# A change to a kernel

A Trainium2 kernel in Tile. Each change is traced through the code before it is run; then its result is given, and at the end why.

## The inputs

From the reference program:

~~~python
D_MODEL = 1024
BATCH = 1
SEQ = 512
DEPTH = 2
CHUNK = 64
N_MIXERS = 2
N_SB_LAYERS = (DEPTH + 1) // 2
N_RG_LAYERS = DEPTH // 2
SB_HEADS = 16
SB_HEAD_DIM = D_MODEL // SB_HEADS
Q_BLOCK = 128
RG_WIDTH = D_MODEL
RG_BLOCKS = 16
RG_BLOCK_DIM = RG_WIDTH // RG_BLOCKS
RG_CONV = 4
RG_C = 8.0
D_FF = 4 * D_MODEL
EPS = 1e-6
kernel_name = 'hybrid_stickbreak_rglru_encoder'
_drawn_inputs = setup_inputs
def setup_inputs(seed: int = 0) -> dict:
    key = jax.random.key(seed)
    ks = jax.random.split(key, 20)
    f32 = jnp.float32
    res_scale = (2.0 * DEPTH) ** -0.5
    x = jax.random.normal(ks[0], (BATCH, SEQ, D_MODEL), f32)
    norm_mix = 1.0 + 0.02 * jax.random.normal(ks[1], (DEPTH, D_MODEL), f32)
    norm_mlp = 1.0 + 0.02 * jax.random.normal(ks[2], (DEPTH, D_MODEL), f32)
    mlp_w1 = jax.random.normal(ks[3], (DEPTH, D_MODEL, D_FF), f32) * D_MODEL ** -0.5
    mlp_w2 = jax.random.normal(ks[4], (DEPTH, D_FF, D_MODEL), f32) * (D_FF ** -0.5 * res_scale)
    sb_w_qkv = jax.random.normal(ks[5], (N_SB_LAYERS, D_MODEL, 3 * D_MODEL), f32) * D_MODEL ** -0.5
    sb_w_o = jax.random.normal(ks[6], (N_SB_LAYERS, D_MODEL, D_MODEL), f32) * (D_MODEL ** -0.5 * res_scale)
    rg_w_in = jax.random.normal(ks[7], (N_RG_LAYERS, D_MODEL, 2 * RG_WIDTH), f32) * D_MODEL ** -0.5
    rg_conv_w = jax.random.normal(ks[8], (N_RG_LAYERS, RG_CONV, RG_WIDTH), f32) * RG_CONV ** -0.5
    rg_conv_b = 0.01 * jax.random.normal(ks[9], (N_RG_LAYERS, RG_WIDTH), f32)
    rg_w_a = jax.random.normal(ks[10], (N_RG_LAYERS, RG_BLOCKS, RG_BLOCK_DIM, RG_BLOCK_DIM), f32) * RG_BLOCK_DIM ** -0.5
    rg_b_a = 0.01 * jax.random.normal(ks[11], (N_RG_LAYERS, RG_WIDTH), f32)
    rg_w_x = jax.random.normal(ks[12], (N_RG_LAYERS, RG_BLOCKS, RG_BLOCK_DIM, RG_BLOCK_DIM), f32) * RG_BLOCK_DIM ** -0.5
    rg_b_x = 0.01 * jax.random.normal(ks[13], (N_RG_LAYERS, RG_WIDTH), f32)
    u = jax.random.uniform(ks[14], (N_RG_LAYERS, RG_WIDTH), f32, 0.9, 0.999)
    s = u ** (1.0 / RG_C)
    rg_lambda = jnp.log(s) - jnp.log1p(-s)
    rg_w_o = jax.random.normal(ks[15], (N_RG_LAYERS, RG_WIDTH, D_MODEL), f32) * (RG_WIDTH ** -0.5 * res_scale)
    norm_final = 1.0 + 0.02 * jax.random.normal(ks[16], (D_MODEL,), f32)
    return {'x': x, 'norm_mix': norm_mix, 'norm_mlp': norm_mlp, 'mlp_w1': mlp_w1, 'mlp_w2': mlp_w2,
            'sb_w_qkv': sb_w_qkv, 'sb_w_o': sb_w_o, 'rg_w_in': rg_w_in, 'rg_conv_w': rg_conv_w,
            'rg_conv_b': rg_conv_b, 'rg_w_a': rg_w_a, 'rg_b_a': rg_b_a, 'rg_w_x': rg_w_x,
            'rg_b_x': rg_b_x, 'rg_lambda': rg_lambda, 'rg_w_o': rg_w_o, 'norm_final': norm_final}
def setup_inputs(seed=0):
    import zlib
    import numpy as np
    out = dict(_drawn_inputs(seed))
    spreads = {}
    factors = {'norm_mix': 4.687,
     'norm_mlp': 3.514,
     'rg_conv_b': 13.136,
     'rg_b_a': 64.0,
     'rg_b_x': 51.19,
     'norm_final': 8.1}
    for name, (base, spread) in spreads.items():
        noise = np.random.default_rng([zlib.crc32(name.encode()), seed]).standard_normal(out[name].shape)
        drawn = base * np.exp(spread * noise) if base else spread * noise
        out[name] = __import__('jax').numpy.asarray(drawn.astype(out[name].dtype))
    for name, factor in factors.items():
        out[name] = (out[name] * factor).astype(out[name].dtype)
    return out
~~~

## The kernel

This version passes the check below. Parts that the changes do not touch are left out, as marked.

~~~python
from contextlib import ExitStack, nullcontext
from itertools import chain, count, islice
import numpy as np
import concourse.bass as bass
import concourse.tile as tile
from concourse import mybir
from concourse.masks import make_identity
from concourse._compat import with_exitstack
F32 = mybir.dt.float32
F32R = mybir.dt.float32r
AF = mybir.ActivationFunctionType
ALU = mybir.AluOpType
PSUM = bass.MemoryType.PSUM
P = 128
S = 512
D = 1024
C = D // P
# ... lines 18 to 30 left out
CUT = 2
# ... lines 32 to 36 left out
SUMS = 5
# ... lines 38 to 56 left out
):
    nc = tc.nc
    V, A, G, PE = nc.vector, nc.scalar, nc.gpsimd, nc.tensor
    const = ctx.enter_context(tc.tile_pool(name="const", bufs=1))
    wpool = ctx.enter_context(tc.tile_pool(name="wpool", bufs=4))
    work = ctx.enter_context(tc.tile_pool(name="work", bufs=2))
    psum = ctx.enter_context(tc.tile_pool(name="psum", bufs=2, space=PSUM))
    TAGS = ("acc", "acc", "t", "t", "o", "o")
    turn = [0]
    def bank(tag=None):
        if tag is None:
            tag = TAGS[turn[0] % len(TAGS)]
            turn[0] += 1
        return psum.tile([P, S], F32, tag=tag, name=f"ps_{tag}")
    def f(ap):
        return ap.bitcast(F32)
# ... lines 73 to 82 left out
    A.activation(work.tile([P, 1], F32, tag="rt", name="early"), eps_t, AF.Sqrt)
# ... lines 84 to 95 left out
        A.activation(r, ps, AF.Sqrt, bias=eps_t, scale=1.0 / D)
        V.reciprocal(r, r)
        return r
    class Squares:
        def __init__(self):
            self.acc = work.tile([P, S], F32, tag="ssq", name="ssq", bufs=1)
            self.begun = False
        def chunk(self, c, xc, last=None, pool=None, e=V):
# ... lines 104 to 127 left out
    def slab_parts(src, cuts):
        raw = wpool.tile([P, C, P], F32, tag="raw", name="raw", bufs=3)
        wh = wpool.tile([P, C, P], F32R, tag="wh", name="wh")
        wl = wpool.tile([P, C, P], F32R, tag="wl", name="wl")
# ... lines 132 to 134 left out
        def part(i):
            k = slice(*cuts[i : i + 2])
            A.copy(wh[:, k, :], raw[:, k, :])
            V.tensor_tensor(wl[:, k, :], raw[:, k, :], f(wh[:, k, :]), ALU.subtract)
# ... lines 139 to 142 left out
    def slab(src, cut=1, ks=range(C)):
        raws = rawpools[next(loads) % len(rawpools)]
        raw = raws.tile([P, C, P], F32, tag="raw", name="raw", bufs=3 if raws is wpool else 1)
# ... lines 146 to 148 left out
        wh = pool.tile([P, C, P], F32R, tag="wh", name="wh")
        wl = pool.tile([P, C, P], F32R, tag="wl", name="wl")
# ... lines 151 to 160 left out
    def three(ps, ah, al, wh, wl, start, stop):
        PE.matmul(ps, wh, ah, start=start, stop=False)
        PE.matmul(ps, wl, ah, start=False, stop=False)
        PE.matmul(ps, wh, al, start=False, stop=stop)
    def dense(src, ah, al, tag=None, halves=None, ks=range(C), ps=None):
        wh, wl = halves or slab(src, ks=ks)
        ps = bank(tag) if ps is None else ps
# ... lines 168 to 170 left out
    def beside(ws, ah, al, pss, at, ks=range(C)):
# ... lines 172 to 182 left out
    def softplus():
        ab, pp, den, s1, s2, pl, _, _ = lams.values()
# ... lines 185 to 207 left out
    NB = S // P
# ... lines 209 to 215 left out
    with ExitStack() as actx:
        hp = actx.enter_context(tc.tile_pool(name="hp", bufs=2))
        sp = actx.enter_context(tc.tile_pool(name="sp", bufs=1))
        later = sp.tile([P, S], F32, tag="later", name="later")
# ... lines 220 to 276 left out
        def qk_steps(i, pair, then, halves=None, tag="acc"):
# ... lines 278 to 288 left out
        for _ in range(WARM):
# ... lines 290 to 293 left out
        first = [bank("acc") for _ in range(2)]
        sums = work.tile([P, S], F32, tag="ssq", name="ssq", bufs=1)
# ... lines 296 to 353 left out
        def v_steps(m, tags=("acc",) * NB):
            if m:
                ws = [slab(w_v[m, i], CUT) for i in range(2)]
            else:
                ws = [u[:2] for u in parts[4:]]
# ... lines 359 to 362 left out
            ws = [[t.rearrange("p (k two) f -> p k (two f)", two=2) for t in u] for u in ws]
# ... lines 364 to 409 left out
        class Spread:
            def __init__(self, tiles, k0):
                self.tiles = [t.rearrange("p (k f) -> p k f", f=P) for t in tiles]
                self.k0 = k0
# ... lines 414 to 416 left out
        def late_slab(c, k0, tags):
            raw = wpool.tile([P, C, P], F32, tag="raw", name="raw", bufs=3)
# ... lines 419 to 428 left out
        turns = [0]
        def score_steps(pair):
            for j in range(2):
                for qb in range(NB):
# ... lines 433 to 438 left out
                    keep = home_tile("keep", 4, "keep")
# ... lines 440 to 463 left out
        def low():
            pair, o = lows.pop()
            V.tensor_tensor(bl[:, pair, :], o, f(bh[:, pair, :]), ALU.subtract)
        def value_steps(pair):
            po, ready, left = {}, {}, {}
            o = None
            def turn(j, kb):
# ... lines 471 to 489 left out
            def times(j, kb):
                nonlocal o
                if o is None:
                    o = home_tile("osum", 1, "osum")
                if kb == 0:
                    po[j] = bank("o")
                mh, ml, q0 = ready[j, kb]
                vt = v[pair // 2, kb][:, pair % 2 * 2 + j, :]
                PE.matmul(po[j][:, q0:], vt, mh, start=kb == 0, stop=False)
                PE.matmul(po[j][:, q0:], vt, ml, start=False, stop=kb == NB - 1)
                if kb == NB - 1:
                    tmp = hp.tile([HD, S], F32, tag="otmp", name="otmp", bufs=1)
                    A.copy(tmp, po[j][HD:, :])
                    V.tensor_tensor(o[half[j], :], po[j][:HD, :], tmp, ALU.add)
            order = [(j, kb) for j in range(2) for kb in range(NB)]
# ... lines 505 to 553 left out
        steps = chain(*(g for g, _ in fill))
        n_fill = sum(n for _, n in fill)
        due = sorted(
            (start + i * span / n, x, i)
            for x, (gen, n, start, span) in enumerate(chains) for i in range(n)
        )
        done = 0
        for i in range(n_fill):
# ... lines 562 to 566 left out
            if i == LATE:
# ... lines 568 to 570 left out
                for c in early:
                    G.tensor_tensor(x[c], x[c], early[c], ALU.add)
            next(steps)
            if i in (SUMS, BROAD):
                next(inv)
            if i == LATE // 2:
                soft.send(marks["keep"])
            while done < len(due) and due[done][0] < i + 1:
                next(chains[due[done][1]][0])
                done += 1
        for _, x, _ in due[done:]:
            next(chains[x][0])
        for gen in (steps, *(c[0] for c in chains)):
            assert next(gen, None) is None
        for c in range(C - 1):
            for _ in so_more(c, C - 1):
# ... lines 587 to 589 left out
        x.append(home_tile(*HOMES[7], "x"))
        nc.sync.dma_start(out=x[7], in_=xT[:, 7, :])
    def add_x(c, ps):
        V.tensor_tensor(x[c], x[c], ps, ALU.add)
    def residual(srcs, gname, begun={}, ready={}):
        for c in range(C):
            add_x(c, begun[c][0] if c in begun else dense(srcs[c], bh, bl, halves=ready.get(c)))
            halves(gname, c, x[c])
    residual(w_so, "mlp0", so, so_next)
# ... lines 599 to 604 stand in the diff
            "P5": (5, "b11", "b12", "V", 3, False),
            "P6": (3, "b11", "b22", "X", 1, True),
            "P3": (4, "b22", None, "V", 1, False),
            "P7": (6, "b12", "b22", "X", 3, True),
            "P2": (1, "b21", None, "W", 0, False),
            "P4": (2, "b11", "b21", "X", 2, False),
        }
        SOURCES = {"b11": (0, 0), "b12": (0, 1), "b21": (1, 0), "b22": (1, 1)}
# ... lines 613 to 618 stand in the diff
            ]
            self.begun, self.a = set(), {}
            self.turns = count()
            self.blocks = ExitStack()
            self.bp = self.blocks.enter_context(tc.tile_pool(name=f"blocks{layer}", bufs=2))
            self.u, self.lows, self.s3, self.slots = {}, {}, [], None
            self.s41 = self.bp.tile([P, C // 2, S], F32R, tag="s41", name="s41", bufs=1)
        def y(self, t, h):
            return self.c[t // 2 * 2 + h][:, t % 2, :]
        def bank(self):
            tag = self.BANKS[next(self.turns) % 8]
            return bank("acc" if tag == "a" else tag)
        def u_tile(self, p):
            if p not in self.u:
# ... lines 633 to 639 stand in the diff
                ws = [slab(w_m1[self.layer, i]) for i in range(2)]
                beside(ws, xgh, xgl, self.first, {})
            if self.first:
                ps = self.first.pop(0)
            else:
                ps = dense(w_m1[self.layer, c], xgh, xgl, ps=self.bank())
            p, i, a = c // 4, c % 4 // 2, c % 2
            t = self.u_tile(p)[:, i, 1:3, :] if a else self.u_tile(p)[:, i, 0:4:3, :]
            A.activation(t, ps.rearrange("p (h n) -> p h n", h=2), AF.Relu)
            self.square(t)
        def places(self, p):
            if p not in self.a:
                if p == 0:
                    self.a[p] = [
                        t.rearrange("p c s -> p (c s)")[:, : 14 * HS].rearrange(
# ... lines 655 to 658 left out
                else:
                    self.a[p] = [
                        self.bp.tile([P, 2, BLOCKS, HS], F32R, tag=t, name=t, bufs=1)
                        for t in ("sh", "sl")
                    ]
            return self.a[p]
# ... lines 665 to 679 stand in the diff
                c, ts = ((k, lo), (C // 2 + k, lo), (C // 2 + k, hi))[block]
                return xgh[:, c, ts], xgl[:, c, ts]
            if block == 3:
                return self.s2(k), self.lows[k][:, lo]
            if block == 6:
                return xgh[:, k, hi], self.lows[k][:, hi]
            ts = lo if block == 4 else hi
            return self.s41[:, k, ts], self.lows[C // 2 + k][:, ts]
        def s2(self, k):
            return (bh, bl)[k // 2][:, C - 1, k % 2 * HS : (k % 2 + 1) * HS]
        def sums_of_x(self, k):
            lo, hi = slice(0, HS), slice(HS, S)
# ... lines 692 to 700 stand in the diff
            V.tensor_tensor(v[:, lo], u[:, lo], v[:, lo], ALU.add)
        def low(self, c):
            n = len(self.lows)
            if n == 0:
                t = self.mp.tile([P, S], F32R, tag="low", name="low", bufs=1)
            else:
                tag, bufs = HOMES[0] if n % 2 else HOMES[C // 2]
                t = home.tile([P, S], F32R, tag=tag, name="low", bufs=bufs)
            self.lows[c] = t
            return t
        def halves_of_sums(self, k):
            lo, hi = slice(0, HS), slice(HS, S)
            u, v = x[k], x[C // 2 + k]
            if k % 2 == 0:
                self.s3.append(work.tile([P, S], F32R, tag="r", name="s3"))
            s3 = self.s3[-1][:, hi if k % 2 else lo]
            low = self.low(k)
            A.copy(self.s2(k), u[:, lo])
            V.tensor_tensor(low[:, lo], u[:, lo], f(self.s2(k)), ALU.subtract)
            A.copy(s3, u[:, hi])
            V.tensor_tensor(low[:, hi], u[:, hi], f(s3), ALU.subtract)
            low = self.low(C // 2 + k)
            A.copy(self.s41[:, k, :], v)
            V.tensor_tensor(low, v, f(self.s41[:, k, :]), ALU.subtract)
        def replace(self):
            for i, t in enumerate(self.s3):
                A.copy(xgh[:, 2 * i : 2 * i + 2, HS:], f(t).rearrange("p (k n) -> p k n", k=2))
        def slots_of(self, p):
            if p == 0:
                u = self.u_tile(p)
                return [u[:, :, j, :] for j in range(4)]
            tags = ("sq", "sq", "r", "r")
            return [
                work.tile([P, S], F32, tag=t, name="u").rearrange("p (i n) -> p i n", i=2) for t in tags
# ... lines 735 to 796 stand in the diff
        }
        FROM_UP = {
            (0, "b11"): (0, "b11"), (0, "b12"): (0, "b12"), (1, "b11"): (0, "b22"),
            (1, "b12"): (1, "b22"), (0, "b22"): (1, "b12"), (1, "b22"): (1, "b11"),
        }
        def units(self, sources, come_from):
            if self.slots is None:
                self.slots = {at: i for i, at in enumerate(come_from)}
            else:
                self.slots = {at: self.slots[old] for at, old in come_from.items()}
            return [{"src": src} for src in sources]
        def load(self, units, *ats):
            for g, tag in ats:
                t = self.bp.tile([P, 2, S], F32, tag=f"b{self.slots[g, tag]}", name=tag, bufs=1)
                nc.sync.dma_start(out=t.rearrange("p j n -> p (j n)"), in_=units[g]["src"](tag))
                units[g][tag] = t
        def from_up(self, q4):
            return self.units(
                [
                    lambda tag, p=p: w_up[self.layer, q4 - 1, p, *self.SOURCES[tag]].rearrange(
                        "p k n -> p (k n)"
                    )
                    for p in range(2)
                ],
                self.FROM_DOWN,
            )
        def from_down(self, q4):
            return self.units(
                [
                    lambda tag, g=g: w_dn[self.layer, q4, g, *self.SOURCES[tag]].rearrange(
                        "p j n -> p (j n)"
                    )
                    for g in range(2)
                ],
                self.FROM_UP,
            )
        def operand(self, raw, high=None, low=None):
            pool = wpools[next(slabs) % len(wpools)]
            wh = pool.tile([P, C, P], F32R, tag="wh", name="wh")
# ... lines 836 to 861 stand in the diff
            wh, wl = w
            for jj in range(2):
                h, l = (t[:, jj, block, ts] for t in self.a[g])
                first, last = new and g == jj == 0, g == jj == 1
                for n, (m, y) in enumerate(((h, wh), (h, wl), (l, wh))):
                    PE.matmul(
                        ps, m, y[:, jj, cols], start=first and n == 0,
                        stop=last and n == 2, skip_group_check=not new,
                    )
        def collect(self, name, i, ps, cols=slice(0, S)):
            out, less = self.PRODUCTS[name][4:]
            y = self.c[out][:, i, cols]
# ... lines 874 to 928 stand in the diff
                if c % 2:
# ... lines 930 to 935 stand in the diff
                if c in range(1, 5):
                    for n in range(2 * c - 2, 2 * c):
                        with tc.issue_after(self.squares.ins):
                            self.sq.chunk(n, x[n], e=V)
# ... lines 940 to 972 stand in the diff
        dram = mctx.enter_context(tc.tile_pool(name="dram", bufs=1, space=bass.MemoryType.DRAM))
        away = dram.tile([P, C, S], F32, tag="away", name="away")
        squares = Squares()
        last = {}
        def feature(c, tag):
            pt = bank(tag)
            for t in range(NB):
                PE.transpose(
                    pt[:, t * P : (t + 1) * P], mlp.y(t, c // 4)[:, c % 4 * P : (c % 4 + 1) * P],
# ... lines 982 to 984 left out
            last["low"] = halves("mix1", c, x[c])
        def end(ws, xs):
            for i in range(2):
                for g in range(2):
                    mlp.times("P4", g, i, ws[g], xs[i], False)
                mlp.collect("P4", i, xs[i])
                if i == 0:
                    for c in range(4, C):
                        feature(c, "zzoo"[c - 4])
                        squares.chunk(c, x[c], e=G)
        def between(c):
            nc.sync.dma_start(out=away[:, c, :], in_=x[c])
            if c == C - 1:
                soft.send(mlp.ready)
        def back():
            for c in range(C):
# ... lines 1001 to 1007 stand in the diff
            {
                1: lambda: [feature(c, "z") for c in range(2)],
                2: lambda: [feature(c, "o") for c in range(2, 4)],
            },
            (*range(4, C), *range(4)),
        )
        behind[0] = last["low"].ins
        third = slab(w_in[C + 2])
        behind[0] = None
        sq = squares
        with tc.tile_pool(name="squares", bufs=4) as pool:
            for c in range(4):
                sq.chunk(c, x[c], last["low"], pool)
# ... lines 1021 to 1024 left out
    with ExitStack() as rctx:
# ... lines 1026 to 1028 left out
        for i in range(2):
            t = rp1.tile([P, 2, P], F32, tag=f"graw{i}", name=f"graw{i}")
            G.memset(t, 0.0)
            graws.append(t)
        def gate_weights(c):
            raw = graws[c % 2]
            for j in range(2):
                a = slice(j * HD, (j + 1) * HD)
                nc.sync.dma_start(out=raw[a, :, a], in_=w_gate[a, c])
            wh = rp2.tile([P, 2, P], F32R, tag="gh", name="gh", bufs=3)
            wl = rp2.tile([P, 2, P], F32R, tag="gl", name="gl", bufs=3)
            A.copy(wh, raw)
            V.tensor_tensor(wl, raw, f(wh), ALU.subtract)
# ... lines 1042 to 1045 left out
        def after(act):
            return tc.issue_after(act.ins) if act is not None else nullcontext()
        xc, aa, om, z, hs, gin, gw = ({} for _ in range(7))
        TURNS = ["acc", "acc", "t", "t", "o", *("acc", "acc", "t", "t") * 3]
        turns = [0, 0]
        first = [*begin]
# ... lines 1052 to 1054 left out
        def dense_in(i):
            adding[0] = turns[0] >= 6
            if r is None:
                first.append(bank("t"))
                beside([third], xgh, xgl, first[2:], {4: norm})
# ... lines 1060 to 1064 left out
        def conv(c):
# ... lines 1066 to 1082 left out
            high = A.copy(xch, x0)
            low = V.tensor_tensor(xcl, x0, f(xch), ALU.subtract)
# ... lines 1085 to 1158 left out
    with ExitStack() as mctx:
        lp = mctx.enter_context(tc.tile_pool(name="last", bufs=1))
        mlp = Mlp(mctx, 1)
        def between(c):
# ... lines 1163 to 1165 left out
            for h in range(2):
                pt = mlp.bank()
                for i in range(4):
                    PE.transpose(
                        pt[:, i * P : (i + 1) * P], x[4 * h + i][:, t * P : (t + 1) * P], ident
                    )
                A.copy(mlp.y(t, h), pt)
                mlp.begun.add((t // 2 * 2 + h, t % 2))
        gb = []
        def factors():
            for h in range(2):
                gb.append(home_tile(*HOMES[h], "gb"))
# ... lines 1178 to 1180 left out
        A.activation(lp.tile([P, 1], F32, tag="rt", name="early"), eps_t, AF.Sqrt)
        ss = lp.tile([P, NB, 3], F32, tag="ss", name="ss")
        bias = lp.tile([P, NB], F32, tag="bias", name="bias")
        def square(t, h, i, cols=slice(0, S), end=False):
            junk = work.tile([P, S], F32, tag="sq", name="junk")
            A.activation(
                junk[:, cols], mlp.y(t, h)[:, cols], AF.Square, accum_out=ss[:, t, i : i + 1]
            )
            if not end:
                A.activation(
                    bias[:, t : t + 1], ss[:, t, i : i + 1], AF.Identity,
                    bias=bias[:, t : t + 1] if i else eps_t, scale=1.0 / D,
                )
        def scaled(t, h, cols=slice(0, S)):
            y = mlp.y(t, h)[:, cols]
            G.tensor_tensor(y, y, gb[h][:, cols], ALU.mult)
        def finish(t, h, i, cut=None, last=None):
            ts = slice(t * P, (t + 1) * P)
            rt = work.tile([P, 1], F32, tag="rt", name="rt")
            A.activation(rt, ss[:, t, i : i + 1], AF.Sqrt, bias=bias[:, t : t + 1], scale=1.0 / D)
            V.reciprocal(rt, rt)
            done, y = mlp.y(t, 1 - h), mlp.y(t, h)
            A.activation(done, done, AF.Copy, scale=rt)
            nc.sync.dma_start(out=out[ts, (1 - h) * S : (2 - h) * S], in_=done)
            with tc.issue_after(last.ins) if last else nullcontext():
                V.scalar_tensor_tensor(
                    y[:, cut:], y[:, cut:], rt, gb[h][:, cut:],
                    ALU.mult, ALU.mult,
                )
            if cut:
                V.tensor_scalar(y[:, :cut], y[:, :cut], rt, None, ALU.mult)
            nc.sync.dma_start(out=out[ts, h * S : (h + 1) * S], in_=y)
        def end(ws, xs):
            for t in range(2):
# ... lines 1215 to 1221 stand in the diff
            for g in range(2):
                mlp.times("P4", g, 0, ws[g], xs[0], False)
            mlp.collect("P4", 0, xs[0])
            square(2, 0, 1, end=True)
            finish(2, 0, 1)
            mlp.collect("P4", 1, xs[1])
            for i in range(2):
                cols = slice(i * HS, (i + 1) * HS)
                ps = mlp.bank()[:, :HS]
                for g in range(2):
                    mlp.times("P4", g, 1, ws[g], ps, True, cols)
                mlp.collect("P4", 1, ps, cols)
                square(3, 0, 1 + i, cols, end=i == 1)
                if i == 0:
# ... lines 1236 to 1242 stand in the diff
    ("mix0", C), ("mix1", C), ("mlp0", C), ("mlp1", C), ("conv", 4 * C),
    ("conv_b", C), ("b_a", C), ("b_x", C), ("lam", C),
):
    COLS[_name] = (_n, _w)
    _n += _w
# ... lines 1248 to 1253 left out
def kernel(**inputs):
# ... lines 1255 to 1287 left out
    args = [
        nc.dram_tensor(f"in_{k}", a.shape, mybir.dt.from_np(a.dtype), kind="ExternalInput").ap()
        for k, a in arrays.items()
    ]
    args.append(nc.dram_tensor("out_0", (S, D), F32, kind="ExternalOutput").ap())
# ... lines 1293 to 1296 left out
~~~

## The check

Each version is built for the chip and then run in the instruction-level simulator with its race detector on. The run must end, and the outputs must be finite and agree with the reference within bounds. A version can fail by a data race, a semaphore race, a deadlock, NaN or inf, wrong values, a read of memory that it has not written, or a refusal by the build. The simulator fills memory that was never written with NaN and refuses most reads of bytes that still belong to an earlier tile. Tile gives a tile its slot at its first write; tiles of one tag take their slots in the order in which the code first writes them, while other ready work may be reordered; a deadlock over slots is found when the kernel is built.

## Change 1, to the kernel above

~~~diff
--- before.py
+++ after.py
@@ -599,6 +599,19 @@
     NQ = DFF // D
     HS = S // 2
     BLOCKS = 7
+    class Ordered:
+        def __init__(self, e):
+            self.e, self.on, self.prev = e, False, None
+        def __getattr__(self, name):
+            def do(*args, **kwargs):
+                with tc.issue_after(self.prev.ins) if self.prev else nullcontext():
+                    ins = getattr(self.e, name)(*args, **kwargs)
+                if self.on:
+                    self.prev = ins
+                return ins
+            return do
+        def turn(self, on):
+            self.on, self.prev = on, None
     class Mlp:
         PRODUCTS = {
             "P1": (0, "b11", None, "X", 0, False),
@@ -613,6 +626,7 @@
         BANKS = "oottaazz"
         def __init__(self, ctx, layer):
             self.layer, self.sq, self.first = layer, Squares(), None
+            self.V, self.A = Ordered(V), Ordered(A)
             self.mp = ctx.enter_context(tc.tile_pool(name=f"mlp{layer}", bufs=2))
             self.c = [
                 self.mp.tile([P, 2, S], F32, tag=f"c{i}", name=f"c{i}", bufs=1) for i in range(4)
@@ -633,7 +647,7 @@
                 self.u[p] = self.mp.tile([P, 2, 4, HS], F32, tag="u", name="u", bufs=1)
             return self.u[p]
         def square(self, t):
-            self.squares = A.activation(t, t, AF.Square)
+            self.squares = self.A.activation(t, t, AF.Square)
         def squared(self, c):
             if self.first is None:
                 self.first = [self.bank() for _ in range(2)]
@@ -665,15 +679,15 @@
         def split(self, p, i, of, to):
             h, l = (t[:, i, to, :] for t in self.places(p))
             u = self.u[p][:, i, of, :]
-            self.high = A.copy(h, u)
-            self.ready = V.tensor_tensor(l, u, f(h), ALU.subtract)
+            self.high = self.A.copy(h, u)
+            self.ready = self.V.tensor_tensor(l, u, f(h), ALU.subtract)
         SUMS = (
             (2, 3, 2, ALU.subtract), (3, 0, 3, ALU.subtract), (0, 2, 0, ALU.subtract), (1, 0, 1, ALU.add),
         )
         def sums(self, p, i):
             u = self.u[p]
             for out, x, y, op in self.SUMS:
-                self.last_sum = V.tensor_tensor(u[:, i, out, :], u[:, i, x, :], u[:, i, y, :], op)
+                self.last_sum = self.V.tensor_tensor(u[:, i, out, :], u[:, i, x, :], u[:, i, y, :], op)
         def xa(self, block, k):
             lo, hi = slice(0, HS), slice(HS, S)
             if block in (0, 1, 2):
@@ -692,9 +706,9 @@
             u, v = x[k], x[C // 2 + k]
             for c in (k, C // 2 + k):
                 g = col(f"mlp{self.layer}")[:, c : c + 1]
-                with tc.issue_after(self.high.ins):
+                with tc.issue_after(self.cut_high.ins):
                     A.activation(x[c], x[c], AF.Identity, scale=g)
-            with tc.issue_after(self.ready.ins):
+            with tc.issue_after(self.cut.ins):
                 V.tensor_tensor(v[:, hi], u[:, hi], v[:, hi], ALU.subtract)
             V.tensor_tensor(u[:, hi], u[:, lo], u[:, hi], ALU.subtract)
             V.tensor_tensor(u[:, lo], v[:, hi], u[:, lo], ALU.subtract)
@@ -735,62 +749,22 @@
             ]
         def split_slot(self, p, t, to):
             h, l = (a[:, :, to, :] for a in self.places(p))
-            self.high = A.copy(h, t)
-            self.ready = V.tensor_tensor(l, t, f(h), ALU.subtract)
-        def up(self, q4, p, unit, far):
-            us = self.slots_of(p)
-            banks = {}
-            for name in ("P1", "P5", "P6", "P3", "P7", "P2", "P4"):
-                w = [t.rearrange("p j n -> p (j n)") for t in self.block(unit, name, far)]
-                w = [t.rearrange("p (k n) -> p k n", n=2 * P) for t in w]
-                block, _, _, to, *_ = self.PRODUCTS[name]
-                new = to not in banks
-                if new:
-                    banks[to] = self.bank()
-                ps = banks[to]
-                for i in range(2):
-                    for k in range(C // 2):
-                        h, l = self.xa(block, k)
-                        wh, wl = (t[:, k, i * P : (i + 1) * P] for t in w)
-                        for n, (m, y) in enumerate(((wh, h), (wl, h), (wh, l))):
-                            PE.matmul(
-                                ps[:, i * HS : (i + 1) * HS], m, y,
-                                start=new and i == k == n == 0,
-                                stop=i == 1 and k == C // 2 - 1 and n == 2,
-                                skip_group_check=not new,
-                            )
-                three = ps.rearrange("p (i n) -> p i n", i=2)
-                with tc.high_priority():
-                    wait = {"P1": 0, "P6": 1, "P5": 2, "P7": 3}.get(name)
-                    if wait is not None:
-                        A.copy(us[wait], three)
-                    done, x, y, op = {
-                        "P3": (1, three, us[1], ALU.subtract),
-                        "P7": (2, us[2], us[3], ALU.subtract),
-                        "P2": (0, us[0], three, ALU.add),
-                        "P4": (3, three, None, None),
-                    }.get(name, (None,) * 4)
-                    if done is None:
-                        continue
-                    t = us[done]
-                    if op:
-                        V.tensor_tensor(t, x, y, op)
-                    A.activation(t, t if op else three, AF.Relu)
-                    self.square(t)
-                    if p and name != "P4":
-                        self.split_slot(p, t, done)
-                    elif name == "P2":
-                        self.split(p, slice(0, 2), slice(0, 3), slice(0, 3))
-            with tc.high_priority():
-                if p == 0:
-                    self.sums(p, slice(0, 2))
-                    for i in range(2):
-                        self.split(p, i, slice(0, 4), slice(3, 7))
-                    return
-                for out, x, y, op in self.SUMS:
-                    self.last_sum = V.tensor_tensor(us[out], us[x], us[y], op)
-                for j in (2, 0, 1, 3):
-                    self.split_slot(p, us[j], 3 + j)
+            self.A.copy(h, t)
+            self.V.tensor_tensor(l, t, f(h), ALU.subtract)
+        def up(self, name, w, ps, new):
+            block = self.PRODUCTS[name][0]
+            w = [t.rearrange("p j (k n) -> p (j k) n", n=2 * P) for t in w]
+            for i in range(2):
+                for k in range(C // 2):
+                    h, l = self.xa(block, k)
+                    wh, wl = (t[:, k, i * P : (i + 1) * P] for t in w)
+                    for n, (m, y) in enumerate(((wh, h), (wl, h), (wh, l))):
+                        PE.matmul(
+                            ps[:, i * HS : (i + 1) * HS], m, y,
+                            start=new and i == k == n == 0,
+                            stop=i == 1 and k == C // 2 - 1 and n == 2,
+                            skip_group_check=not new,
+                        )
         FROM_DOWN = {
             (0, "b11"): (0, "b22"), (0, "b12"): (1, "b22"), (0, "b22"): (0, "b12"),
             (1, "b11"): (1, "b12"), (1, "b12"): (0, "b11"), (1, "b22"): (1, "b11"),
@@ -836,26 +810,32 @@
             wl = pool.tile([P, C, P], F32R, tag="wl", name="wl")
             wh, wl = (t.rearrange("p (j k) f -> p j (k f)", j=2) for t in (wh, wl))
             with tc.issue_after(high.ins) if high else nullcontext():
-                A.copy(wh, raw)
+                self.cut_high = self.A.copy(wh, raw)
             with tc.issue_after(low.ins) if low else nullcontext():
-                self.cut = V.tensor_tensor(wl, raw, f(wh), ALU.subtract)
+                self.cut = self.V.tensor_tensor(wl, raw, f(wh), ALU.subtract)
             return wh, wl
-        def block(self, unit, name, far, ahead=None, high=None, low=None):
-            _, b, to, *_ = self.PRODUCTS[name]
+        def source(self, unit, name):
+            b = self.PRODUCTS[name][1]
             if b == "b21":
                 t = wpool.tile([P, C, P], F32, tag="raw", name="raw", bufs=3)
                 t = t.rearrange("p (j k) f -> p j (k f)", j=2)
                 nc.sync.dma_start(out=t.rearrange("p j n -> p (j n)"), in_=unit["src"](b))
                 unit[b] = t
-            raw = unit[b]
-            if to and name in far:
+            return unit[b]
+        def added(self, unit, name, ahead=None):
+            _, b, to, *_ = self.PRODUCTS[name]
+            if name in self.FAR:
                 G.dma_start(
-                    out=raw.rearrange("p j n -> p (j n)"), in_=unit["src"](to), accum_op=ALU.add
+                    out=unit[b].rearrange("p j n -> p (j n)"), in_=unit["src"](to), accum_op=ALU.add
                 )
             elif to:
                 with tc.issue_after(ahead.ins) if ahead else nullcontext():
-                    self.sum = V.tensor_tensor(raw, raw, unit[to], ALU.add)
+                    self.V.tensor_tensor(unit[b], unit[b], unit[to], ALU.add)
+        def block(self, unit, name, ahead=None, high=None, low=None):
+            raw = self.source(unit, name)
+            self.added(unit, name, ahead)
             return self.operand(raw, high, low)
+        FAR = "P7", "P4"
         def times(self, name, g, i, w, ps, new, cols=slice(0, S)):
             block = self.PRODUCTS[name][0]
             ts = slice(i * P, (i + 1) * P)
@@ -874,55 +854,162 @@
             t = NB * less + out // 2 * 2 + i
             scale = self.rr[:, t : t + 1]
             if (out, i) in self.begun:
-                self.added = V.scalar_tensor_tensor(y, ps, scale, y, ALU.mult, ALU.add)
+                self.gained = self.V.scalar_tensor_tensor(y, ps, scale, y, ALU.mult, ALU.add)
             else:
                 self.begun.add((out, i))
                 A.activation(y, ps, AF.Identity, scale=scale)
         ORDERS = {
             "first": "P1 0 P5 0 P2 0 P1 1 P5 1 P6 0 P6 1 P3 0 P3 1 P7 0 P7 1 P2 1 P4 0 P4 1",
             "mid": "P1 0 P5 0 P1 1 P2 0 P5 1 P6 0 P6 1 P3 0 P3 1 P7 0 P7 1 P2 1 P4 0 P4 1",
-            "last": "P1 0 P5 0 P2 0 P1 1 P2 1 P5 1 P6 0 P6 1 P3 0 P3 1 P7 0 P7 1 P4 0 P4 1",
+            "last": "P1 0 P5 0 P1 1 P2 0 P5 1 P2 1 P6 0 P6 1 P3 0 P3 1 P7 0 P7 1 P4 0 P4 1",
         }
-        def down(self, q4, units, far, end=None, then={}):
-            sums, last_cut, ws, cuts = {}, {}, {}, []
-            order = self.ORDERS["last" if end and self.layer else "mid" if q4 else "first"].split()
-            order = [(name, int(g)) for name, g in zip(order[::2], order[1::2])]
-            def product(name, g, w=None, held=()):
-                w = w or self.block(units[g], name, far, *held)
+        def order(self, kind):
+            order = self.ORDERS[kind].split()
+            return [(name, int(g)) for name, g in zip(order[::2], order[1::2])]
+        def part(self, sums, name, g, w):
+            to = self.PRODUCTS[name][3]
+            if to not in sums:
+                sums[to] = [self.bank() for _ in range(2)]
+            for i in range(2):
+                self.times(name, g, i, w, sums[to][i], name in ("P1", "P5", "P2"))
+        def down(self, units, then):
+            sums = {}
+            for n, (name, g) in enumerate(self.order("first")):
+                held = {
+                    3: (self.last_sum, self.squares, self.last_sum),
+                    4: (self.ahead[1], *self.ahead),
+                }.get(n, ())
+                self.part(sums, name, g, self.block(units[g], name, *held))
+                if g:
+                    for i in range(2):
+                        self.collect(name, i, sums[self.PRODUCTS[name][3]][i])
+                for x in then.get(n, ()):
+                    x()
+        UP = "P1", "P5", "P6", "P3", "P7", "P2", "P4"
+        STEPS = 28
+        def later(self, ups, end):
+            steps = []
+            for q4 in range(1, NQ):
+                kind = "last" if self.layer and q4 == NQ - 1 else "mid"
+                steps += [("up", q4, p, name) for p in range(2) for name in self.UP]
+                steps += [("down", q4, g, name) for name, g in self.order(kind)]
+            units, ws, sums, us = {("up", 1): ups}, {}, {}, {}
+            def unit(i):
+                kind, q4, g, _ = steps[i]
+                return units[kind, q4][g]
+            def add(i):
+                if i < len(steps) and steps[i][3] in ("P5", "P6"):
+                    self.added(unit(i), steps[i][3])
+            def make(i):
+                if i >= len(steps):
+                    return
+                name = steps[i][3]
+                ws[i] = self.operand(self.source(unit(i), name))
+                for before, x in (("P5", "P7"), ("P6", "P4")):
+                    if name == before:
+                        self.added(unit(i), x)
+            def prepare(i):
+                if i < len(steps) and steps[i][0] == "up" and steps[i][3] == "P7":
+                    return
+                if i - 1 in range(len(steps)) and i - 1 not in ws and i > 2:
+                    make(i - 1)
+                make(i)
+                add(i + 1)
+            def load(i):
+                q4, at = i // self.STEPS + 1, i % self.STEPS
+                if at == 0:
+                    self.turns = count(4)
+                    self.u.clear()
+                    del self.a[1]
+                elif at == 4:
+                    units["down", q4] = self.from_down(q4)
+                    self.load(units["down", q4], (0, "b11"), (0, "b12"), (1, "b11"))
+                elif at == 11:
+                    self.load(units["down", q4], (1, "b12"), (0, "b22"), (1, "b22"))
+                elif at == 14 and q4 == NQ - 1:
+                    end.ready()
+                elif at == 22 and q4 < NQ - 1:
+                    units["up", q4 + 1] = self.from_up(q4 + 1)
+                    self.load(units["up", q4 + 1], (0, "b11"), (0, "b12"), (0, "b22"), (1, "b11"))
+                elif at == 25 and q4 < NQ - 1:
+                    self.load(units["up", q4 + 1], (1, "b12"), (1, "b22"))
+            def leave(i):
+                ahead = i + 4
+                if i < 0:
+                    return prepare(ahead)
+                kind, q4, p, name = steps[i]
+                at = sums[kind, q4, p if kind == "up" else 0]
+                bank = at[self.PRODUCTS[name][3]]
+                if kind == "down":
+                    if p:
+                        for n in range(2):
+                            self.collect(name, n, bank[n])
+                    for _ in range(2 if i % self.STEPS == 16 else 1):
+                        if waiting:
+                            self.split_slot(*waiting.pop(0))
+                    return prepare(ahead)
+                u, three = us[p], bank.rearrange("p (i n) -> p i n", i=2)
+                keep = {"P1": 0, "P6": 1, "P5": 2, "P7": 3}.get(name)
+                if keep is not None:
+                    self.A.copy(u[keep], three)
+                done, x, y, op = {
+                    "P3": (1, three, u[1], ALU.subtract),
+                    "P7": (2, u[2], u[3], ALU.subtract),
+                    "P2": (0, u[0], three, ALU.add),
+                    "P4": (3, three, None, None),
+                }.get(name, (None,) * 4)
+                if op:
+                    self.V.tensor_tensor(u[done], x, y, op)
+                if name == "P4":
+                    self.A.activation(u[3], three, AF.Relu)
+                    self.square(u[3])
+                    if p:
+                        for out, x, y, op in self.SUMS:
+                            self.V.tensor_tensor(u[out], u[x], u[y], op)
+                prepare(ahead)
+                if op:
+                    self.A.activation(u[done], u[done], AF.Relu)
+                    self.square(u[done])
+                    if p:
+                        self.split_slot(p, u[done], done)
+                    elif name == "P2":
+                        self.split(p, slice(0, 2), slice(0, 3), slice(0, 3))
+                elif name == "P4" and p:
+                    self.split_slot(p, u[2], 5)
+                    waiting[:] = [(p, u[j], 3 + j) for j in (0, 1, 3)]
+                elif name == "P4":
+                    self.sums(p, slice(0, 2))
+                elif name == "P1" and p:
+                    for n in range(2):
+                        self.split(0, n, slice(0, 4), slice(3, 7))
+            waiting = []
+            make(0)
+            add(1)
+            make(1)
+            add(2)
+            make(2)
+            for e in (self.V, self.A):
+                e.turn(True)
+            for i, (kind, q4, g, name) in enumerate(steps):
+                load(i)
+                leave(i - 1)
+                if i == len(steps) - 2:
+                    break
+                if kind == "down":
+                    self.part(sums.setdefault((kind, q4, 0), {}), name, g, ws.pop(i))
+                    continue
+                if name == "P1":
+                    us[g] = self.slots_of(g)
+                banks = sums.setdefault((kind, q4, g), {})
                 to = self.PRODUCTS[name][3]
-                new = name in ("P1", "P5", "P2")
-                if to not in sums:
-                    sums[to] = [self.bank() for _ in range(2)]
-                for i in range(2):
-                    self.times(name, g, i, w, sums[to][i], new)
-                if g:
-                    first = {"P2": self.sum, "P5": last_cut.get("P6")}.get(name) if ws else None
-                    with tc.issue_after(first.ins) if first else nullcontext():
-                        for i in range(2):
-                            self.collect(name, i, sums[to][i])
-            if end is None:
-                for n, at in enumerate(order):
-                    product(*at, held=((), (), (self.last_sum, self.squares, self.last_sum),
-                                       *((self.ready, self.high, self.ready),) * 2)[n] if n < 5 else ())
-                    for x in then.get(n, ()):
-                        x()
-                return
-            def prepare(name, g):
-                ahead = cuts[-2] if len(cuts) > 1 else None
-                if (name, g) == ("P5", 1):
-                    ahead = self.ready
-                ws[name, g] = self.block(units[g], name, far, ahead)
-                cuts.append(self.cut)
-                last_cut[name] = self.cut
-            for at in order[:3]:
-                prepare(*at)
-            for at, ahead in zip(order[:-2], (*order[3:], None)):
-                if ahead:
-                    prepare(*ahead)
-                product(*at, ws.pop(at))
-            end([ws["P4", g] for g in range(2)], sums["X"])
-        FAR_UP, FAR_DOWN = ('P7', 'P4'), ('P7', 'P4')
-        def quarters(self, between, far, end):
+                new = to not in banks
+                if new:
+                    banks[to] = self.bank()
+                self.up(name, ws.pop(i), banks[to], new)
+            for e in (self.V, self.A):
+                e.turn(False)
+            end([ws[len(steps) - 2 + g] for g in range(2)], sums["down", NQ - 1, 0]["X"])
+        def quarters(self, between, end):
             for c in range(C):
                 self.squared(c)
                 p, i = c // 4, c % 4 // 2
@@ -930,6 +1017,7 @@
                     self.split(p, i, slice(0, 3), slice(0, 3))
                     self.sums(p, i)
                     self.split(p, i, slice(0, 4), slice(3, 7))
+                    self.ahead = self.high, self.ready
                 if c == 0:
                     units = self.from_down(0)
                     self.load(units, *self.FROM_UP)
@@ -940,33 +1028,20 @@
                 if c == C - 2:
                     self.rr = self.sq.inv_squares(self.bank())
                 between(c)
-            for q4 in range(NQ):
-                self.turns = count(4 if q4 else 2)
-                if q4:
-                    self.u.clear()
-                    del self.a[1]
-                    ups = units
-                    self.up(q4, 0, ups[0], self.FAR_UP)
-                    units = self.from_down(q4)
-                    self.load(units, (0, "b11"), (0, "b12"), (1, "b11"))
-                    self.up(q4, 1, ups[1], self.FAR_UP)
-                    self.load(units, (1, "b12"), (0, "b22"), (1, "b22"))
-                if q4 == NQ - 1:
-                    end.ready()
-                    self.down(q4, units, far, end)
-                    break
-                ups = []
-                def first(q4=q4, ups=ups):
-                    ups += self.from_up(q4 + 1)
-                    self.load(ups, (0, "b11"), (0, "b12"), (0, "b22"), (1, "b11"))
-                then = {10: [first]}
-                if q4 == 0:
-                    for k in range(C // 2):
-                        then[k + 2] = [lambda k=k: self.sums_of_x(k), lambda k=k: self.halves_of_sums(k)]
-                    then[7] = [self.replace]
-                self.down(q4, units, self.FAR_DOWN, then=then)
-                units = ups
-                self.load(units, (1, "b12"), (1, "b22"))
+            self.turns = count(2)
+            ups = []
+            def first():
+                ups[:] = self.from_up(1)
+                self.load(ups, (0, "b11"), (0, "b12"), (0, "b22"), (1, "b11"))
+            then = {
+                k + 4: [lambda k=k: self.sums_of_x(k), lambda k=k: self.halves_of_sums(k)]
+                for k in range(C // 2)
+            }
+            then[9] = [self.replace]
+            then[10] = [first]
+            self.down(units, then)
+            self.load(ups, (1, "b12"), (1, "b22"))
+            self.later(ups, end)
             self.blocks.close()
     with ExitStack() as mctx:
         mlp = Mlp(mctx, 0)
@@ -1001,7 +1076,7 @@
                 x[c] = home_tile(*HOMES[c], "x")
                 nc.sync.dma_start(out=x[c], in_=away[:, c, :])
         end.ready = back
-        mlp.quarters(between, ("P7", "P4"), end)
+        mlp.quarters(between, end)
         begin = [bank("acc") for _ in range(2)]
         beside(
             [slab(w_in[C + i]) for i in range(2)], xgh, xgl, begin,
@@ -1215,7 +1290,7 @@
                 square(t, 0, 0)
                 scaled(t, 0)
                 square(t, 1, 1, end=True)
-                finish(t, 1, 1, last=mlp.added)
+                finish(t, 1, 1, last=mlp.gained)
             for t in range(2, 4):
                 square(t, 1, 0)
                 scaled(t, 1)
@@ -1236,7 +1311,7 @@
                     scaled(3, 0, cols)
             finish(3, 0, 2, HS)
         end.ready = factors
-        mlp.quarters(between, ("P7", "P4"), end)
+        mlp.quarters(between, end)
 COLS = {}
 _n = 0
 for _name, _w in (
~~~

### Trace

1. The hunks, in order.
- `Ordered`: wraps an engine; when on, each call gets `tc.issue_after(self.prev.ins)`.
- `Mlp.__init__`: `self.V`, `self.A`. `square`, `split`, `sums`, `split_slot` use them.
- `sums_of_x`: anchors change to `self.cut_high` and `self.cut`.
- `up`: one product per call; its drains move to `leave`.
- `operand`, `source`, `added`, `block`: raw tiles `b0`.. and tags `raw`, `wh`, `wl`.
- `collect`: `self.added` becomes `self.gained`; `ORDERS["last"]` moves both P2 later.
- `down` keeps quarter 0; `later` pipelines 84 steps over PSUM tags, `u`, `sh`/`sl`, work `sq`/`r`.
- `quarters`: sets `self.ahead`, moves the `then` indices; the callers change.

2. Names. `added` is now a method; the old attribute had one printed reader, `finish(..., last=mlp.added)`, changed to `mlp.gained`. `soft.send(mlp.ready)` runs in `between(7)`; `split` still sets `self.ready`. `cut_high` and `cut` are set in `operand`, which runs five times before `sums_of_x(0)` at n=4. `self.ahead` is (high, ready) and expands to (ready, high, ready): a V, an A and a V instruction, matching ahead/high/low. `turn` is a real method, so `__getattr__` is not reached for it.

3. Weight view in `up`. `wh` is [P,2,512]; `"p j (k n) -> p (j k) n"` with n=256 gives [P,4,256], with j stepping 512 and k 256. These are the same bytes as the old two rearrangements. `PE.matmul` operands and start/stop flags are the same: `start` only at i=k=n=0 of a new bank. That clears the bank's bits, and the i=1 half then overwrites on clear bits, as the Trainium skill's PSUM page states for one `first_mm` in a bank.

4. Start of `later`. `make(0)` cuts P1 from b11; `add(1)` does b11 += b12; `make(1)` cuts P5 and then issues P7's DMA b12 += b22; `add(2)` does b11 += b22; `make(2)` cuts P6 and issues P4's DMA b11 += b21. Does P7's accumulate damage b12 before P5 has added it? No: `add(1)` precedes `make(1)`, and Tile orders the write behind that read.

5. Steady operands. Step i calls `prepare(i+3)` through `leave(i-1)`. i=0: P3. i=1: `prepare(4)` is up P7 and returns. i=2: `prepare(5)` finds 4 absent and makes P7, then P2. i=3: P4. The skipped call loses only `add(5)`, which is P2, a no-op. So is any product unmade at `ws.pop(i)`? P7 is made at 2 and popped at 4. At most four operands are live (2,3,4,5 at step 2), the old last-quarter depth of three prepared plus one. The extra entries of `wpools` are not printed; `wpool` itself has four buffers.

6. Mid down: 14 P1 0, 15 P5 0, 16 P1 1, 17 P2 0, 18 P5 1, 19 P6 0, 20 P6 1, 21 P3 0, 22 P3 1, 23 P7 0, 24 P7 1, 25 P2 1, 26 P4 0, 27 P4 1. `prepare(17)` adds P5 1 after P1 1 was cut; `prepare(18)` adds P6 0 after P5 0; `prepare(19)` adds P6 1 after `make(18)`. Each b11 gets its sums in the order of products. "last" has P2 1 at 19 and P6 at 20 and 21; the same holds.

7. Raw slots, one buffer each. Load at 4 takes up's (0,b11), (0,b12), (0,b22); their last cuts, P4, P7, P3, were made at steps 3, 2, 0. Load at 11 takes (1,b22), (1,b12), (1,b11): cuts 10, 11, 13 were made at steps 7, 9, 10. Load at 22 takes down's (0,b22), (1,b22), (0,b12), (1,b12): cuts through 24 were made by step 21. Load at 25 takes (0,b11), (1,b11): cuts 26 and 27 were made at 23 and 24. Every new tile therefore follows its predecessor's last reader. First use also follows loading: `prepare(14)` runs at 11 after `load(11)`, and `prepare(28)` at 25.

8. PSUM with `count(4)`: up 0 takes a,a,z; up 1 z,o,o; down X t,t, V a,a, W z,z. V at 15 needs up 0's banks, last read in `leave(6)`. W at 17 needs the z bank of up 1's X, read in `leave(13)` at step 14. The next quarter's a banks follow `leave(22)`. X's t banks are read in `leave(27)`, ahead of step 42. Quarter 0 uses t,t,a,a,z,z. No bank waits on a later instruction. Each `leave(i-1)` stands before product i, so partial-sum reads precede further accumulation and Tile orders them.

9. Up values. P1 goes to u0, P5 to u2, P6 to u1; P3 gives u1 = V-u1; P7 fills u3, then u2 -= u3; P2 adds to u0; P4 gives relu in u3. Originals are split before the sums: P2's `split` for p=0 and `split_slot` for 1,2,0 are traced before P4's `leave`. Sums run in the order of SUMS, after the square of u3. All three squares of 0,1,2 precede too.

10. Blocks 3 to 6. For p=0, `leave(7)` splits them at step 8; the first reader is 15. For p=1, block 5 comes in `leave(13)`; `waiting` holds 3,4,6, popped in `leave(14)`, `leave(15)`, `leave(16)`, the last by step 17. Readers: P5 1 at 18 (block 5), P6 1 at 20 or 21, P3 1 and P7 1 later. The second pop at 16 is guarded by `if waiting`. Is a block read unwritten? No; all writes precede their readers.

11. Dropped tiles. `load` at 0 clears `u` and deletes `a[1]`; `leave(27)` touches neither. The new `u` is first written after old splits at step 8 of the prior quarter, and new `sh`/`sl` in `leave(10)` after product 27. Work `sq`/`r` tiles of p=1 end by `leave(16)`. The two `s3` tiles on `r` end in `replace` at n=9, after `halves_of_sums(3)` at n=7.

12. Can the V and A chains close a cycle? Each edge points to an earlier instruction in code order; slot waits in 5, 7, 8 and 11 point backwards too. The cut of i+3 waits on matmuls of i-1, which need operands cut earlier. Acyclic.

13. End. `end.ready()` runs at step 70, after product 69 and so after the last readers of `xgh` and `lows`, so replacing home tiles is ordered. At 79 to 82 the prepare indices reach 82 to 85; for 84 and 85 the range tests return. The loop breaks at 82 after `leave(81)`; `ws[82]` and `ws[83]` are P4 0 and P4 1, X is uncollected for P4, as `end` expects. In layer 1, P2 1 was collected before `square(0..1)`. The blocks pool closes after `end`.

14. Quarter 0 `down`: indices 4 to 7, 9, 10 lie within 14 steps. `first` at n=10 follows P7 1's cut, so the b22/b12 slots are free; the remaining two load after P4 1. `ups[:] =` fills the list that the closure and `later` share.

15. No printed fault. The riskiest new access is P7's early DMA into b12, closed by `add` of P5 preceding `make` of P5; next is slot depth with four operands live, closed by `wpool` bufs=4 as far as printed. The forecast is a pass.

Verdict before the run: it passes the check (chance of passing: 86 in 100).

### Result

The version read memory that it had not written, or went out of bounds.

~~~text
RuntimeError: Attempt to read data for sbuf tensor sh_4231 (id: 652) accessed memory that's potentially conflicting with
  - sh_3393 (line 675, id: 554)
~~~

## Trying a fix

The read is of `sh_4231` (id 652), on bytes still owned by the earlier tile `sh_3393` (id 554), made at line 675 in `places`. So a block of the newer tile was never written. In `leave` for P4 with p=1, `op` starts as None, but `for out, x, y, op in self.SUMS` rebinds it; the last entry leaves `ALU.add`. `if op:` then holds with `done` 3: relu and square hit `u[3]` again and `split_slot` writes it to block 3. The `elif` that writes block 5 and fills `waiting` is skipped, so blocks 4, 5 and 6 stay unwritten. P5 1 at step 18 reads block 5. The repair must keep the product's `op`; renaming the loop's variables does so at the source. The loop in `sums` is in a function of its own.

~~~diff
--- before.py
+++ after.py
@@ -965,6 +965,6 @@
                     self.square(u[3])
                     if p:
-                        for out, x, y, op in self.SUMS:
-                            self.V.tensor_tensor(u[out], u[x], u[y], op)
+                        for out, left, right, how in self.SUMS:
+                            self.V.tensor_tensor(u[out], u[left], u[right], how)
                 prepare(ahead)
                 if op:
~~~

With `op` still None after the sums, P4 with p=1 reaches its own branch: block 5 is split at step 14, and blocks 3, 4 and 6 at steps 15, 16 and 17, all before P5 1 at 18. No tile or buffer is added. The new risk is that these splits now join the V and A chains, with `u` slots held to step 17; every printed wait points backwards. A fault hidden in later quarters or `end` remains possible, but a pass is favoured. Chance of passing: 85 in 100.

The patched version passed the check.

The run confirms the cause and that no second fault shows in this check; the patched version was not run on a chip. The patch cures the fault. It only renames the loop's variables, so it gives up nothing of the change and adds no order. The printed code shows no other place to mend: the same loop in `sums` shares its function with no later test of `op`. The forecast's account of the steps agrees with the code.

## Why change 1 failed

A Python `for` header assigns its names in the whole function and leaves them at the last entry; it opens no scope of its own. A branch that tests such a name later sees the loop's value.

The earlier `up` had the same loop, but after its loop over names, with no later test of `op`. By the code, a chip would be harmed too: it would multiply stale blocks 4 to 6 and a wrong block 3.

The trace in hindsight. Step 10 went wrong. It says "block 5 comes in `leave(13)`; `waiting` holds 3,4,6" and answers "Is a block read unwritten? No". It took for granted that P4 with p=1 reaches `elif name == "P4" and p`, which holds only while `op` keeps the `None` of the table.

Running `leave(13)` line by line would have shown it: `op` differs between the first `if op:` and the second. Step 9 listed the sums of that same call without noting that the loop header assigns `op`. It also missed the second Relu and Square on `u[3]`.

Step 10 did see that the pop is guarded by `if waiting`. That guard is what lets the empty list pass silently. Step 15's "No printed fault" was false: the loop and both tests of `op` are printed in the diff. It ranked P7's early DMA and slot depth as the riskiest places and never named this branch.

To carry over. When a change puts a Python loop ahead of a branch in the same function, check whether the loop header rebinds a name that the branch tests, and run the one call in which both execute.
